# A change to a kernel

A Trainium2 kernel in Tile. Each change is traced through the code before it is run; then its result is given, and at the end why.

## The inputs

From the reference program:

~~~python
D_MODEL = 1024
BATCH = 1
SEQ = 512
DEPTH = 1
CHUNK = 128
A_GROUPS = 8
A_WIDTH = 1024
A_GROUP_DIM = A_WIDTH // A_GROUPS
N_HEADS = 8
N_KV_HEADS = 2
HEAD_DIM = 128
IDX_HEADS = 8
IDX_DIM = 64
TOPK_MAX = 256
Q_BLOCK = 128
ROPE_THETA = 500000.0
ROT_DIM = HEAD_DIM // 4
IDX_ROT_DIM = IDX_DIM // 4
D_FF = -(-8 * D_MODEL // (3 * 256)) * 256
EPS = 1e-6
NEG_INF = -1e30
IN_SIZES = (A_WIDTH, A_WIDTH, N_HEADS * HEAD_DIM, N_KV_HEADS * HEAD_DIM,
            N_KV_HEADS * HEAD_DIM, IDX_HEADS * IDX_DIM, IDX_DIM, IDX_HEADS,
            D_MODEL, D_MODEL)
IN_COLS = sum(IN_SIZES)
kernel_name = "hybrid_gated_gmlp_dsa_block"
_drawn_inputs = setup_inputs
def setup_inputs(seed: int = 0) -> dict:
    key = jax.random.key(seed)
    ks = jax.random.split(key, 24)
    f32 = jnp.float32
    nrm = lambda k_, shape, scale: jax.random.normal(k_, shape, f32) * scale
    d = D_MODEL
    x = jax.random.normal(ks[0], (BATCH, SEQ, d), f32)
    c = jax.random.normal(ks[1], (BATCH, d), f32)
    offset = jax.random.randint(ks[2], (BATCH, 1), 0, 1024, dtype=jnp.int32)
    positions = offset + jnp.arange(SEQ, dtype=jnp.int32)[None, :]
    return {
        "x": x,
        "c": c,
        "positions": positions,
        "w_ada": nrm(ks[3], (DEPTH, d, 6 * d), 0.5 * d ** -0.5),
        "b_ada": nrm(ks[4], (DEPTH, 6 * d), 0.02),
        "norm1_g": 1.0 + nrm(ks[5], (DEPTH, d), 0.02),
        "w_in": nrm(ks[6], (DEPTH, d, IN_COLS), d ** -0.5),
        "gmlp_ln_g": 1.0 + nrm(ks[7], (DEPTH, A_WIDTH), 0.02),
        "gmlp_ln_b": nrm(ks[8], (DEPTH, A_WIDTH), 0.02),
        "gmlp_w_s": nrm(ks[9], (DEPTH, A_GROUPS, CHUNK, CHUNK), 0.5 * CHUNK ** -0.5),
        "gmlp_b_s": 1.0 + nrm(ks[10], (DEPTH, A_GROUPS, CHUNK), 0.02),
        "idx_k_ln_g": 1.0 + nrm(ks[11], (DEPTH, IDX_DIM), 0.02),
        "idx_k_ln_b": nrm(ks[12], (DEPTH, IDX_DIM), 0.02),
        "w_proj_a": nrm(ks[13], (DEPTH, A_WIDTH, d), A_WIDTH ** -0.5),
        "w_proj_b": nrm(ks[14], (DEPTH, N_HEADS * HEAD_DIM, d), (N_HEADS * HEAD_DIM) ** -0.5),
        "w_out": nrm(ks[15], (DEPTH, d, d), d ** -0.5),
        "norm2_g": 1.0 + nrm(ks[16], (DEPTH, d), 0.02),
        "w_ffn_in": nrm(ks[17], (DEPTH, d, 2 * D_FF), d ** -0.5),
        "w_ffn_out": nrm(ks[18], (DEPTH, D_FF, d), D_FF ** -0.5),
        "final_norm_g": 1.0 + nrm(ks[19], (d,), 0.02),
    }
def setup_inputs(seed=0):
    import zlib
    import numpy as np
    out = dict(_drawn_inputs(seed))
    spreads = {}
    factors = {'b_ada': 2.858,
     'norm1_g': 8.0,
     'gmlp_ln_g': 8.0,
     'gmlp_ln_b': 8.0,
     'gmlp_b_s': 8.0,
     'idx_k_ln_g': 8.0,
     'idx_k_ln_b': 8.0,
     'norm2_g': 8.0,
     'final_norm_g': 2.837}
    for name, (base, spread) in spreads.items():
        noise = np.random.default_rng([zlib.crc32(name.encode()), seed]).standard_normal(out[name].shape)
        drawn = base * np.exp(spread * noise) if base else spread * noise
        out[name] = __import__('jax').numpy.asarray(drawn.astype(out[name].dtype))
    for name, factor in factors.items():
        out[name] = (out[name] * factor).astype(out[name].dtype)
    return out
~~~

## The kernel

This version passes the check below. Parts that the changes do not touch are left out, as marked.

~~~python
import math
from collections import deque
from contextlib import ExitStack
import concourse.bass as bass
import concourse.tile as tile
from concourse import mybir
from concourse._compat import with_exitstack
F32 = mybir.dt.float32
F32R = mybir.dt.float32r
I32 = mybir.dt.int32
AF = mybir.ActivationFunctionType
OP = mybir.AluOpType
AX = mybir.AxisListType
S = 512
D = 1024
# ... lines 16 to 24 left out
def _plan():
# ... lines 26 to 30 left out
    return {
        "w_in": [(k, 1, ((3072, 256), (2048, 512))) for k in range(8)]
# ... lines 33 to 45 left out
def block_kernel(ctx: ExitStack, tc: tile.TileContext, x, x_t, w_in,
# ... lines 47 to 49 left out
    T, V, A, P, SY = nc.tensor, nc.vector, nc.scalar, nc.gpsimd, nc.sync
    ctx.enter_context(tc.manual_schedule())
    tiny = ctx.enter_context(tc.tile_pool(name="tiny", bufs=1))
    base = ctx.enter_context(tc.tile_pool(name="base", bufs=1))
    psum = ctx.enter_context(tc.tile_pool(name="psum", bufs=1, space=bass.MemoryType.PSUM))
# ... lines 55 to 58 left out
        at, o = {}, 0
# ... lines 60 to 64 left out
    w_in, w_ffn_in, w_ffn_out = (packed(*a) for a in ((w_in, "w_in"), (w_ffn_in, "w_ffn_in"), (w_ffn_out, "w_ffn_out")))
    w_pa, w_pb, w_o = (packed(*a) for a in ((w_proj_a, "w_proj_a"), (w_proj_b, "w_proj_b"), (w_out, "w_out")))
    HOME = {f"S2_{k}": 192 * (1 - k % 2) for k in range(8)} | {"E2": 0, "E3": 192, "E4": 0, "E7": 192, "E1": 0}
    def at_line(pool, tag, dims, dt, name, off=0):
# ... lines 69 to 71 left out
        o = (off - HOME.get(tag, 0)) % 256 // 4
# ... lines 73 to 91 left out
    def add_w(src, kts, c0, n, lo=None, where=None):
        stream.append(dict(kind="w", src=src, kts=kts, c0=c0, n=n, lo=lo or V, where=where))
        wseq.append(len(stream) - 1)
        return len(stream) - 1
    def add_m(dma, fn, early=False, mid=True, deep=1):
        stream.append(dict(kind="m", fn=fn, dma=dma, early=early, mid=not early and mid, deep=deep))
        return len(stream) - 1
    def issue(i):
        e = stream[i]
        if e["kind"] == "m" and e["early"]:
            k = mrot[0]
            mrot[0] += 1
            raw = s2pair(k % 8, F32).rearrange("p a n -> p (a n)")
        elif i in last_raw:
            raw = last_raw[i]()
        elif e["kind"] == "m" and e["mid"]:
            k = e["mid"]
            raw = (vmid if k == "L" else mid).tile([128, 1024], F32, name="mraw", tag=k, bufs=1)
        else:
            raw = base.tile([128, 1024], F32, name="raw", tag="raw", bufs=RAWB)
        e["raw"] = raw
        if e["kind"] == "m":
            e["dma"](raw)
            return
        k0, nk, n = e["kts"][0], len(e["kts"]), e["n"]
        e["view"] = lambda t: t[:, :nk * n].rearrange("p (j n) -> p j n", j=nk)
        SY.dma_start(raw[:, :nk * n], e["src"](k0, nk, e["c0"] if isinstance(e["c0"], tuple) else ((e["c0"], n),)))
        if i in W1[2:7]:
            load_xt(W1.index(i) + 1)
# ... lines 121 to 140 left out
    def ensure(upto):
        upto = min(upto, len(stream) - 1, st["limit"] - 1)
        while True:
            for i in range(st["prep"], min(st["prep"] + 16, len(stream), st["limit"])):
                if "raw" in stream[i]:
                    continue
                if room(i):
                    issue(i)
# ... lines 149 to 154 left out
    def room(i):
# ... lines 156 to 161 left out
        if e["kind"] == "m" and e["mid"]:
            return len(pend) <= e["deep"] or e["mid"] in ("L", "k_hi") and len(pend) == 2 and pend[0]["kind"] != pend[1]["kind"]
        return sum(p["kind"] == "w" or not (p["early"] or p["mid"]) for p in pend) < RAWB
    def get(i, ahead=2):
        k = wseq.index(i)
        asked[0] += 1
        flush_rows(1)
        ensure(wseq[min(k + ahead, len(wseq) - 1)])
        return chunk[i]
# ... lines 171 to 178 left out
    mid = mid_stack.enter_context(tc.tile_pool(name="mid", bufs=1))
# ... lines 180 to 188 left out
    base.tile([128, 16], F32, name="fill")
    def s2pair(k, dt=F32R, name="s2"):
        return at_line(base, f"S2_{k}", (2, S), dt, f"{name}{k}")
# ... lines 192 to 199 left out
    def flush_rows(age):
        while part_sum and part_sum[0][0] + age <= asked[0]:
            part_sum.pop(0)[1]()
    def mod_row(s, kt):
# ... lines 204 to 208 left out
        scale, init = ((1.0, bsh1), (n1c[:, k], bsc1), (1.0, bsh2), (n2c[:, k], bsc2), (1.0, bg1), (1.0, bg2))[s]
        whole = s > 1 or kt
        parts = [slice(0, D)] if whole else [slice(0, 512), slice(512, D)]
        sums = [init[:, k], o] if whole else [init[:, k], half_sum[:, s:s + 1], o]
        def dma(raw):
            for c in list(parts):
                SY.dma_start(raw[:, c], w_shsc[s * D + kt * 128:s * D + (kt + 1) * 128, c])
        def fn(raw, n=2):
            for c in [parts.pop(0) for _ in range(min(n, len(parts)))]:
                V.tensor_tensor_reduce(out=raw[:, c], in0=raw[:, c], in1=(csb if s > 1 else pc)[:, c], scale=scale,
                                       scalar=sums.pop(0), op0=OP.mult, op1=OP.add, accum_out=sums[0])
        return dma, fn
    def gate_out(g):
        V.transpose(gturn, gcol)
        rows = grow[g].rearrange("o (k b j) -> (o k) b j", b=4, j=32)
        for b in range(4):
            SY.dma_start(rows[:, b], gturn[32 * b + 8 * g:32 * b + 8 * g + 8])
    def gate_in(g):
        SY.dma_start(gate_b[1 + g], grow[g][0].partition_broadcast(128))
    gacc = dram.tile([128, D], F32, name="gacc")
    def gate1_row(kt):
        def dma(raw):
            SY.dma_start(raw, w_shsc[4 * D + kt * 128:4 * D + (kt + 1) * 128])
        def add(raw):
            if kt:
                P.dma_start(gacc, raw, accum_op=OP.add)
            else:
                P.dma_start(gacc, raw)
            if kt == 7:
                t0 = tick[0]
                for k, fn in ((2, lambda: gate_fold(64)), (4, lambda: gate_fold(32)), (6, gate_load), (8, gate_sum),
                              (8, lambda: gate_out(0)), (11, lambda: gate_in(0))):
                    sec_done.append((t0 + k, fn))
        def fn(raw):
            A.activation(raw, raw, AF.Copy, scale=ccol[:, kt:kt + 1])
            part_sum.append((asked[0], lambda: add(raw)))
        return dma, fn
    def gate_fold(n):
        P.dma_start(gacc[:n], gacc[n:2 * n], max_dma_last_dim=4096, accum_op=OP.add)
    def gate_load():
        gt.append(base.tile([128, 8, 32], F32, name="gt", tag="acc", bufs=2))
        for q in range(4):
            SY.dma_start(gt[0][32 * q:32 * q + 32], gacc[:32].rearrange("i (k q j) -> q i k j", q=4, j=32)[q])
    def gate_sum():
        t = base.tile([128, 8, 32], F32, name="gt", tag="acc", bufs=2)
        V.transpose(t.rearrange("p k j -> p (k j)"), gt[0].rearrange("p k j -> p (k j)"))
        V.tensor_reduce(gcol[:, 0:8], t, op=OP.add, axis=AX.X)
        V.tensor_add(gcol[:, 0:8], gcol[:, 0:8], bg1)
    def group(src, c0, n=256, K=8, mods=None, pool=False, where=None, nm=1, mraw="A2", deep=1):
        ids = []
        for k0 in range(0, K, 4):
            ids.append(add_w(src, list(range(k0, min(K, k0 + 4))), c0, n,
                             P if pool == 2 or pool and k0 % 8 == 0 else V, where.pop(0) if where else None))
            for _ in range(nm if isinstance(nm, int) else nm[k0 // 4]):
                m = next(mods, None) if mods is not None else None
                if m is not None:
                    add_m(*m, mid=mods is mm_ and (mraw.pop(0) if isinstance(mraw, list) else mraw), deep=deep)
        return ids
    W1M, W1 = [], []
    mods1 = [iter([mod_row(0, kt), mod_row(1, kt)]) for kt in range(8)]
    for c in "00w11w22w33w44w55w66w77w":
        if c == "w":
            W1.append(add_w(w_in, [len(W1)], ((3072, 256), (2048, 512)), 768, "later"))
        else:
            W1M.append(add_m(*next(mods1[int(c)]), True))
    W_Q = [group(w_in, 3584 + 256 * g) for g in range(2)]
    W_VKI = [add_w(w_in, kts, ((3328, 256), (4096, 72)), 328) for kts in ([0, 1, 2], [3, 4, 5], [6, 7])]
    W_Q += [group(w_in, 2048 + 256 * g) for g in range(2, 4)]
    def mods_mid():
        for k in (0, -1, 1, -2, 2, -3, 3, 4, 5, -4, 6, -5, 7):
            yield gate1_row(k) if k >= 0 else mod_row(2, -1 - k)
        for s, k0 in ((2, 5), (3, 0)):
            for kt in range(k0, 8):
                yield mod_row(s, kt)
    mm_ = mods_mid()
    W_GA, W_PA = {}, {}
    row_home = ["G1", "A2", "L", "A2", "G1", "G2", "L", "A1", "A2", "G1", "G2", "L", "G1"]
    for kind, g in (("a", 0), ("a", 1), ("p", 0), ("p", 1), ("a", 2), ("p", 2), ("a", 3), ("p", 3)):
        if kind == "a":
            W_GA[g] = group(w_in, 4168 + 256 * g, pool=2 * (g > 1), mods=mm_, nm=(1, int(g != 2)), mraw=row_home, deep=1 + int(g > 1))
# ... lines 289 to 298 stand in the diff
    mg = [mod_row(5, kt) for kt in range(8)]
    wh = ["E5", "E1", "E0", "E6"]
    W_F = [group(w_ffn_in, c, where=wh) for c in (0, DFF)]
    st["limit"] = len(stream)
    wsum = {n: dram.tile([11 * 128, 512], F32, name=f"wsum{n}") for n in (1, 2, 3, 4)}
    W_Z = {}
    def wsum_at(n, c):
        k = 1 + (c < 5)
        return wsum[n][256 * c:256 * c + 128 * k].rearrange("(p r) n -> p (r n)", r=k)
    def add_z(key):
        W_Z[key] = []
        for c in range(NZ):
            if key in wsum:
                src, k0, c0 = (lambda k0, nk, _, key=key, c=c: wsum_at(key, c)), 2 * c, 0
            else:
                src, k0, c0 = w_ffn_out, KZ[key[0]][2 * c], key[1] * 512
            W_Z[key].append(add_w(src, [k0, k0 + 1][:1 + (c < 5)], c0, 512,
                                  where=("S2_4", "S2_5") if (key, c) == ((1, 1), NZ - 1) else None))
    for key in ((0, 0), 1, 2, (1, 0), 3, 4, (1, 1)):
        add_z(key)
    sw1 = []
    def late_raw(k):
        if not sw1:
            sw1.append(sw(1, F32, "late").rearrange("p a n -> p (a n)"))
        return sw1[0][:, k * 1024:(k + 1) * 1024]
    for k in range(2):
        last_raw[W_Z[1, 1][3 + k]] = lambda k=k: late_raw(k)
    def wsum_steps():
        def step(c, *moves):
            def fn():
                for n, add, src in moves:
                    if isinstance(src, tuple):
                        src = w_ffn_out(KZ[src[0]][2 * c], 1 + (c < 5), ((512 * src[1], 512),))
                    else:
                        src = wsum_at(src, c)
                    if add:
                        P.dma_start(wsum_at(n, c), src, max_dma_last_dim=4096, accum_op=OP.add)
                    else:
                        P.dma_start(wsum_at(n, c), src, max_dma_last_dim=4096)
            return fn
        parts = [[step(c, *m) for m in (
            ((1, 0, (0, 0)), (3, 0, (0, 1))), ((1, 1, (0, 1)), (3, 1, (1, 1))), ((2, 0, 1),), ((2, 1, (1, 1)),),
            ((4, 0, 2),), ((4, 1, (1, 0)),))] for c in range(NZ)]
        order = sum(parts, [])
        return [fn for k in range(0, len(order), 4) for fn in order[k:k + 4] + [None]]
    wsteps = wsum_steps()
    def wstep():
        fn = wsteps.pop(0) if wsteps else None
        if fn:
            k = 20 + sum(w is not None for w in wsteps)
            t = sm[:, k:k + 1]
            A.activation(t, cols[:, 58:59], AF.Copy)
            P.tensor_copy(t, t)
            fn()
    assert next(mm_, None) is None
    sec_done = []
    tick = [0]
    xts = [mid.tile([128, 4, S], F32, name=f"xt{i}", tag=f"P{i}", bufs=1) for i in range(2)]
    def x_kt(kt):
        return xts[kt // 4][:, kt % 4]
    def load_xt(kt):
        SY.dma_start(x_kt(kt), x_t[kt * 128:(kt + 1) * 128, :])
    xt = []
    for i in range(4):
        t = base.tile([128, D], F32, name=f"x{i}", tag=f"X{i}", bufs=1)
        SY.dma_start(t, x[i * 128:(i + 1) * 128, :])
        xt.append(t)
    issue(W1M[0])
    issue(W1M[1])
    sm = tiny.tile([128, 64], F32, name="sm")
    mhalf = tiny.tile([128, 8], F32, name="mhalf")
    P.memset(mhalf, -0.5)
    A.activation(sm[:, 60:61], mhalf[:, 0:1], AF.Silu)
    A.activation(crow, crow, AF.Silu)
    V.tensor_copy(cols[:, 0:67], pack[:, 0:67])
    posi = pack[:, 67:195].bitcast(I32)
    P.tensor_copy(half_sum[:, 16:32], pack[:, 195:211])
    ccol = cols[:, 67:75]
    A.activation(ccol, pack[:, 211:219], AF.Silu)
    lng, lnb, wrow = half_sum[:, 16:24], half_sum[:, 24:32], gcol[:, 16:24]
# ... lines 379 to 386 left out
        return base.tile([128, 512], dt, name=name, tag="t512", bufs=3)
# ... lines 388 to 396 left out
    ch = chain.append
# ... lines 398 to 413 left out
    tab = {"i": mid.tile([128, 2, S], F32, name="tab_i", tag="G2", bufs=1),
           "q": mid.tile([128, 2, S], F32, name="tab_q", tag="G3", bufs=1)}
# ... lines 416 to 434 left out
    def run_chain(n):
        for _ in range(n):
            if chain:
                chain.pop(0)()
# ... lines 439 to 445 left out
    base.tile([128, D], F32, name="home", tag="gate", bufs=1)
    def sec_tasks(flush=False):
        tick[0] += 1
        while sec_done:
            if sec_done[0][0] >= tick[0] and not flush:
                break
            sec_done.pop(0)[1]()
    def sw(k, dt, name, off=0):
        n = 4 * S
# ... lines 455 to 466 left out
        A.activation(hfs[kt], v, AF.Identity, scale=g, bias=sh)
# ... lines 468 to 471 left out
    rb = mid.tile([128, S], F32, name="rb", tag="A0", bufs=1)
# ... lines 473 to 484 left out
        A.activation(junk, xt[i], AF.Square, accum_out=ss1[:, i:i + 1])
# ... lines 486 to 569 left out
    two.append(ctx.enter_context(tc.tile_pool(name="two", bufs=1, space=bass.MemoryType.PSUM)))
# ... lines 571 to 583 left out
    class Packed:
        def __init__(self, tag, srcs):
            self.srcs, self.rows = srcs, 32 * len(srcs)
            self.q = P if tag == "k" else SY
            self.d = [dram.tile([128, S], F32, name=f"pk{tag}{k}") for k in range(2)]
# ... lines 589 to 596 left out
        def fetch(self):
            t = at_line(base, "S2_4", (2, S), F32, "pk") if self.rows < 64 else mid.tile(
                [128, 2, S], F32, name="pk", tag="G0", bufs=1)
            self.a, self.b = t[:, 0], t[:, 1]
            for o, flip in ((self.a, 0), (self.b, 1)):
                for h in range(2):
                    k = self.rows * (h ^ flip)
                    src = self.d[0][k:k + self.rows]
                    if self.rows < 64:
                        src = src[None].to_broadcast([2, 32, S])
# ... lines 607 to 617 left out
    kf = mid.tile([128, 2, S], F32, name="kf", tag="A0", bufs=1)
    mid.tile([128, 16], F32, name="pad")
    qif = [mid.tile([128, 2, S], F32, name=f"qif{i}", tag=f"G{i}", bufs=1) for i in range(2)]
    qi_h = [s2pair(k, F32R, "qih") for k in (0, 1)]
    qi_l = [s2pair(k, F32R, "qil") for k in (2, 3)]
    qf = [base.tile([128, 2, S], F32, name=f"qf{g}", tag=f"X{g}", bufs=1) for g in range(4)]
# ... lines 624 to 650 left out
    def h_split(key):
        if key == "S1":
            t = [at_line(base, f"S2_{k}", (4, 256), F32R, "sh", 192) for k in (6, 7)]
        else:
            t = [(base if g == "gate" else vmid if g == "L" else mid).tile([128, 4, 256], F32R, name="sh", tag=g, bufs=1)
                 for g in {"S2": ("G0", "G1"), "S3": ("k_hi", "k_lo"), "S4": ("gate", "L")}[key]]
        SH[key] = tuple(t)
        split(*t, h_block(key))
    for n in (0, 1):
        mid.tile([128, 4, 256], F32, name="home", tag=("k_hi", "k_lo")[n], bufs=1)
    kk = []
    def k_tiles():
        kk.extend(mid.tile([128, 2, S], F32R, name=t, tag=t, bufs=1) for t in ("k_hi", "k_lo"))
# ... lines 664 to 675 left out
    vmid.tile([128, 1024], F32, name="home", tag="L", bufs=1)
    mid.tile([128, 32], F32, name="fill")
# ... lines 678 to 696 left out
    ki_t = mid.tile([128, 2, S], F32R, name="ki_t", tag="A3", bufs=1)
# ... lines 698 to 700 left out
    def ki_T():
        kp.append(bank(6, "kiT"))
        for tk in range(4):
            T.transpose(kp[0][:, tk * 128:(tk + 1) * 128], kin[:, tk], ident)
    def ki_a():
        p = kp[0]
        kr.append(mid.tile([128, S], F32, name="kr", tag="A1", bufs=1))
        A.activation(kr[0], p, AF.Identity, scale=igc, bias=ibc)
# ... lines 709 to 727 left out
    def idx_acc(u):
# ... lines 729 to 736 left out
        if h == 7:
            masks.append(i)
# ... lines 739 to 753 left out
    def run_bg(us):
        owed[0] += us
        while bg and owed[0] > 0:
            cost, fn = bg.popleft()
            fn()
            owed[0] -= cost
    def need_sco(i):
        while len(bg) > left.get(i, 99):
            bg.popleft()[1]()
    def opt_b(ids, K, rhs, banks, evac, per_chunk=None, post=None, midway=None, step=None, ahead=2, t0=0):
        pb = [bank(b, "pb") for b in banks]
        for i in ids:
            if per_chunk:
                per_chunk()
            hi, lo = get(i, ahead)
# ... lines 769 to 778 left out
            if i == W_PB[3][-1]:
# ... lines 780 to 795 left out
    def idx_accs():
        while masks:
            causal(masks.pop(), FILL)
        while iu[1] < iu[0]:
            idx_acc(units[iu[1]])
            iu[1] += 1
    def idx_mms(n):
        while iu[0] < 24 and n:
# ... lines 804 to 818 left out
    def q_tasks():
        s = qstep[0]
        qstep[0] += 1
        for fn in QT.get(s, []):
# ... lines 823 to 828 left out
    def vki():
        pv.extend(bank(b, f"pv{i}") for i, b in enumerate((4, 5, 2, 3)))
        for ci, i in enumerate(W_VKI):
            q_tasks()
            hi, lo = get(i)
# ... lines 834 to 854 left out
    def av_issue(g, *keys):
        for key in keys:
# ... lines 857 to 860 left out
                t = base.tile([128, 4, 256], F32, name="raw", tag="raw", bufs=RAWB)
            avr[g, key] = t
            SY.dma_start(t, av_src(g, {"T1": "B11", "T3": "B12"}.get(key, key)))
    def av_src(g, b):
        kh, ch = AVB[b]
        c0 = (1024, 1536, 0, 512)[g] + 256 * ch
        return w_in(4 * kh, 4, ((c0, 256),)).rearrange("p (j n) -> p j n", j=4)
# ... lines 868 to 878 left out
    st_limit, st["limit"] = st["limit"], W_GA[0][0]
# ... lines 880 to 904 left out
    def bias_a(*ms):
        for m in ms:
            A.activation(late["wr"][:, m], late["wr"][:, m], AF.Copy, scale=lnb[:, m:m + 1])
    def bias_b():
# ... lines 909 to 916 left out
    def ws_mask():
# ... lines 918 to 920 left out
    for i in (3, 2, 1):
        for _ in range(16):
            bg.append((0.2 + 0.15 * i, lambda i=i: topk_max(i)))
            bg.append((0.35 + 0.14 * i, lambda i=i: topk_replace(i)))
        bg.append((0.15 + 0.1 * i, lambda i=i: topk_end(i)))
# ... lines 926 to 940 left out
    def av_copy(dst, src):
        AV[dst] = bank(dst, "pav")
        A.activation(AV[dst], AV[src], AF.Copy, scale=-1.0)
    def av_keep(k):
        kept[k] = base.tile([128, 512], F32, name="ps", tag="acc", bufs=2)
        A.activation(kept[k], AV[k], AF.Copy)
    S2P, ub = {}, {}
    def av_out(g, k):
        th, ch = k // 2, k % 2
        if g > 1:
            t = 2 * (g - 2) + ch
            if t not in S2P:
                S2P[t] = s2pair(t, F32, "u")
                for m in range(2):
                    ub[2 * t + m] = S2P[t][:, m]
            A.activation(S2P[t][:, :, th * 256:(th + 1) * 256], AV[k].rearrange("p (e n) -> p e n", e=2),
                         AF.Gelu_apprx_tanh)
            return
        c = slice(g * 512 + ch * 256, g * 512 + ch * 256 + 256)
        A.activation(vg[th][:, :, c], AV[k].rearrange("p (e n) -> p e n", e=2), AF.Gelu_apprx_tanh)
    def av_add(k, op, src):
        op(AV[k], AV[k], kept[src])
    pq0, pkk, pq4 = packs["q0"], packs["k"], Packed("q4", qf[2:])
    nmr = sm[:, 32:36]
    def ln_mid():
        V.scalar_tensor_tensor(nmr, mva[:, :, 0], -1.0, rva, op0=OP.mult, op1=OP.mult)
    def ln_v2(tk):
        v = vg[tk // 2][:, tk % 2]
        A.activation(v, v, AF.Identity, scale=rva[:, tk:tk + 1], bias=nmr[:, tk:tk + 1])
    yT = {}
    mp, yv = {}, {}
    def mix_mm(m):
        p = mp[m] = bank(4 + m % 4, "mix")
        for n in range(4):
            T.matmul(p[:, n * 128:(n + 1) * 128], vg[n // 2][:, n % 2, m * 128:(m + 1) * 128], late["wmT"][:, m],
                     start=True, stop=True)
    def mix_ev(m):
        u, p = ub[m], mp[m]
        y = yv[m] = t512("y")
        V.scalar_tensor_tensor(y.rearrange("p (a n) -> p a n", a=4), p.rearrange("p (a n) -> p a n", a=4),
                               lng[:, m:m + 1], late["bsb"][:, m, None, :].to_broadcast([128, 4, 128]),
                               op0=OP.mult, op1=OP.add)
        V.tensor_mul(y, y, u)
        if m % 2:
            hi, lo = (s2pair(k + m // 2, F32R, "y") for k in (0, 4))
            for e in range(2):
                yT[m - 1 + e] = (hi[:, e], lo[:, e])
                split(hi[:, e], lo[:, e], yv[m - 1 + e])
    VT = {}
    def at_slot(s, *fns):
        VT.setdefault(s, []).extend(fns)
    for g in range(4):
        o = 7 * g
        if g:
            at_slot(o - 7, lambda g=g: av_issue(g, "T1", "B11"))
            at_slot(o - 5, lambda g=g: av_acc(g, "T1"))
            at_slot(o - 4, lambda g=g: av_issue(g, "T3"))
            at_slot(o - 3, lambda g=g: av_issue(g, "B22", "B21"))
            at_slot(o - 2, lambda g=g: av_w(g, "B11"), lambda g=g: av_acc(g, "T3"))
            at_slot(o - 1, lambda g=g: av_w(g, "T1"))
        at_slot(o, lambda g=g: av_sum(g, "T2"), lambda g=g: av_w(g, "T2"))
        at_slot(o + 1, lambda g=g: av_w(g, "B21"), lambda g=g: av_acc(g, "T4"))
        at_slot(o + 2, lambda g=g: av_w(g, "T3"))
        at_slot(o + 3, lambda g=g: av_w(g, "B22"))
        at_slot(o + 4, lambda g=g: av_w(g, "T4"))
    at_slot(0, pq0.gather, pq4.gather)
    at_slot(1, lambda: wn_load(0))
    at_slot(3, pkk.turn, wn_mask)
    at_slot(4, lambda: wn_sum(0))
    at_slot(5, pkk.put, lambda: wn_load(1))
    at_slot(7, pkk.scatter, wn_mask)
    at_slot(8, lambda: wn_sum(1))
    at_slot(9, wn_out)
    at_slot(9, lambda: ln_v(0, 0))
    at_slot(10, lambda: ln_v(1, 0))
    at_slot(11, lambda: ln_v(2, 0))
    at_slot(12, lambda: ln_v(3, 0))
    at_slot(14, wn_in)
    at_slot(15, lambda: ln_v(0, 1))
    at_slot(16, lambda: ln_v(1, 1))
# ... lines 1021 to 1029 stand in the diff
                  (23, 1.3), (24, 1.3), (25, 0.6)):
        at_slot(k, lambda us=us: run_bg(us))
    at_slot(26, lambda: ensure(W_GA[0][0]), lambda: mix_ev(0), pq0.fetch)
    at_slot(27, lambda: ensure(W_GA[0][1]), lambda: k_b(0))
    def av_post(g, p):
        if p == 0:
            av_copy(1, 0)
        elif p == 1:
            av_keep(3)
        elif p == 2:
            av_copy(2, 1)
        elif p == 3:
            av_out(g, 0)
            av_add(1, V.tensor_add, 3)
        elif p == 4:
            av_keep(2)
        elif p == 5:
            av_out(g, 1)
            av_add(3, V.tensor_sub, 2)
        else:
            av_out(g, 2)
    for s in range(29):
        if s:
            av_post(*divmod(s - 1, 7))
        for fn in VT.get(s, []):
            fn()
        if s % 7 == 6:
            av_out(s // 7, 3)
        if iu[1] < 24 or masks:
            idx_accs()
        if s == 28:
            break
        g = s // 7
        k, ka, kw, start = AVP[s % 7]
        if start:
            AV[k] = bank(k, "pav")
        (ah, al), (wh, wl) = av_lhs(ka), avw.pop((g, kw))
        for e in range(2):
            o = slice(e * 128, (e + 1) * 128)
            for j in range(4):
                a, w = (ah[:, j, o], al[:, j, o]), (wh[:, j], wl[:, j])
                if g > 1:
                    a, w = (wh[:, j, o], wl[:, j, o]), (ah[:, j], al[:, j])
                mm3(AV[k][:, e * 256:(e + 1) * 256], a, w, start and e + j == 0, j == 3, skip_group_check=True)
        idx_mms(2)
        if s in (24, 26, 27):
            mix_mm((24, 26, 27).index(s))
    gate_b[1] = base.tile([128, D], F32, name="gate1b", tag="gate", bufs=1)
    austep = [0, 0]
    MM = {0: [3, 4], 1: [5, 6], 2: [7]}
    EV = {0: [1, 2], 1: [3, 4], 2: [5, 6], 3: [7]}
    BG = {0: 0.0, 1: 0.0, 2: 0.0, 3: 0.5, 4: 2.2, 5: 3.4, 6: 5.0, 7: 3.8, 8: 5.0, 9: 3.2, 10: 4.0, 11: 3.8, 12: 3.6, 13: 4.2,
          14: 2.4, 15: 1.2}
    PT = {4: [pq0.turn], 5: [pq0.put], 6: [pq4.fetch, pq0.scatter], 9: [pq4.turn], 10: [pq4.put], 11: [pq4.scatter]}
    def au_post():
        for m in MM.get(austep[1], []):
            mix_mm(m)
        austep[1] += 1
    def au_tasks():
        s = austep[0]
        austep[0] += 1
        if s == 0:
            k_b(1)
        for m in EV.get(s, []):
            mix_ev(m)
        for fn in PT.get(s, []):
            fn()
        if s in (12, 13):
            at_split(s - 12)
        run_bg(BG.get(s, 4.6))
    aun = [(i, hp) for i in (3, 2, 1, 0) for hp in range(4)]
    AS = {}
    SCALE = 128 ** -0.5
    def at_split(u, apart=False):
        i, hp = aun[u]
        if i == 0:
            return lambda: None
        qh = mid.tile([128, 2, 128], F32R, name="qh", tag="qh", bufs=2)
        ql = mid.tile([128, 2, 128], F32R, name="ql", tag="ql", bufs=2)
        AS["q", u] = (qh, ql)
# ... lines 1110 to 1114 left out
    part = [mid.tile([128, 4, S], F32, name=f"part{i}", tag=f"P{i}", bufs=1) for i in range(2)]
    sig = {}
    def ga_evac(g):
        def ev(pb):
            sg = sig[g] = mid.tile([128, 2, S], F32, name="sg", tag="A0" if g in (1, 2) else "A3", bufs=1)
# ... lines 1120 to 1123 left out
    def pa_evac(g):
        def ev(pb):
# ... lines 1126 to 1131 left out
            else:
                pa_last.append(mul)
        return ev
    NU = len(aun)
    gbp, gbt, gbn = {}, {}, [0]
    S2B, yb = [], []
    NT = 4
    pd = [dram.tile([32, 4096], F32, name=f"pd{k}") for k in range(NT)]
    def at_qk(u):
# ... lines 1141 to 1143 left out
        for e in range(2):
            p = bank((4 if u < NT and u % 2 else 2) + e, "qk")
# ... lines 1146 to 1151 left out
    def at_soft_a(u):
# ... lines 1153 to 1155 left out
        k = u % 2 if u < NT else (u - NT + 2) % 3
        if k == 2:
            pt = [t512("pt"), t512("pt")]
        else:
            t = mid.tile([128, 2, S], F32, name="pt", tag=f"A{k}", bufs=1)
# ... lines 1161 to 1179 left out
        A.mul(pt[1][:, :n], pt[1][:, :n], mx[:, 7:8])
    def at_soft_b(u):
        i, hp = aun[u]
        n = (i + 1) * 128
        pt, mx = AS["p", u]
        if u >= NT + 5:
            V.reciprocal(mx[:, 6:8], mx[:, 4:6])
        for e in range(1 if u < NT + 5 else 2):
            V.tensor_scalar(pt[e][:, :n], pt[e][:, :n], mx[:, 6 + e:7 + e], None, op0=OP.mult)
    def at_turn(u):
        t = AS["t", u] = mid.tile([128, 4, 4, 2, 32], F32, name="tn", tag=f"G{2 + u % 2}", bufs=1)
        V.transpose(t.rearrange("p c k e j -> p e k c j"),
                    AS["w", u].rearrange("p e (k c j) -> p e k c j", c=4, j=32))
    def at_out(u):
        t = AS["t", u].rearrange("p c k e j -> p (c k) (e j)")
        to = pd[u].rearrange("a (m r x) -> r a m x", r=4, x=64)
        for r in range(4):
            SY.dma_start(to[r], t[32 * r:32 * r + 32])
    def at_in(u):
        t = AS["l", u] = (mid if u % 2 else vmid).tile([128, 1024], F32, name="ld", tag="G1" if u % 2 else "L", bufs=1)
        rows = pd[u].rearrange("a (c m) -> c a m", c=4)
        for c in range(4):
            P.dma_start(t[32 * c:32 * c + 32], rows[c])
    def th_tl(*tags):
        return [mid.tile([128, 4, 256], F32R, name=n, tag=t, bufs=1) for n, t in zip(("th", "tl"), tags)]
    def at_halves(u):
        th, tl = AS["t", u] = th_tl(*(("G2", "G3") if u else ("A2", "A3")))
        for k in (0, 2):
            o, ol = (x[:, k:k + 2].rearrange("p s n -> p (s n)") for x in (th, tl))
            t = AS["l", u][:, 256 * k:256 * k + 512]
            A.activation(o, t, AF.Copy)
            V.tensor_sub(ol, t, f(o))
    def at_T(u):
        i, hp = aun[u]
        pt, _ = AS["p", u]
        th, tl = AS["t", u] = th_tl("A2", "A3")
        ev = []
        for s0 in range(0, i + 1, 2):
            ns = min(2, i + 1 - s0)
            p = bank(4 + s0 // 2, "pT")
            for s in range(ns):
                for e in range(2):
                    T.transpose(p[:, (s * 2 + e) * 128:(s * 2 + e + 1) * 128],
                                pt[e][:, (s0 + s) * 128:(s0 + s + 1) * 128], ident)
            o, ol = (x[:, s0:s0 + ns].rearrange("p s n -> p (s n)") for x in (th, tl))
            ev.append((o, ol, p[:, :ns * 256]))
        for o, ol, p in ev:
            A.activation(o, p, AF.Copy)
            V.tensor_sub(ol, p, f(o))
    def at_pv(u):
        i, hp = aun[u]
        th, tl = AS["t", u]
        g = hp // 2
        p = bank(1 if u < NT else 0, "pv")
        for s in range(i + 1):
            mm3(p[:, :256], (v_hi[:, s, g * 128:(g + 1) * 128], v_lo[:, s, g * 128:(g + 1) * 128]),
                (th[:, s], tl[:, s]), s == 0, s == i)
        AS["o", u] = p[:, :256]
    def at_yb(u):
        i, hp = aun[u]
        o = slice(i * 128, (i + 1) * 128)
        yh, yl = S2B[hp][:, :, o], S2B[4 + hp][:, :, o]
        p = AS["o", u]
        if u < NT:
            yh, yl = (x.rearrange("p e (r j) -> p e r j", r=4) for x in (yh, yl))
            p = p.rearrange("p (r e j) -> p e r j", r=4, e=2)
        else:
            p = p.rearrange("p (e n) -> p e n", e=2)
        A.activation(yh, p, AF.Copy)
        V.tensor_sub(yl, p, f(yh))
    def gb_part(n, ahead=2):
        for k in range(gbn[0], min(gbn[0] + n, 32)):
            g, kt = divmod(k, 8)
            i = W_GB[g][kt // 4]
            hi, lo = get(i, ahead)
            if k % 2 == 0:
                sec_tasks()
            if kt == 0:
                gbp[g] = [bank(b, "pgb") for b in ((0, 1), (7, 6), (1, 7), (6, 1))[g]]
            for m in range(2):
# ... lines 1260 to 1270 stand in the diff
        if s == 0:
            at_qk(0)
            at_split(2)
        pvs = [u for u in (s - 5, s - 3) if 0 <= u < NU and (u < NT) == (u == s - 5)]
        for u in pvs[-1:] if s >= NT + 3 else []:
            at_pv(u)
            at_yb(u)
        q = s + 1 if s + 1 < NT else s if s >= NT else NU
        if q < NU:
            at_qk(q)
        if s < NU:
            at_soft_a(s)
        if s == 2:
            pa_last[0]()
        if NT <= s - 2 < NU:
            at_T(s - 2)
        if 0 < s <= NU:
            at_soft_b(s - 1)
        if 2 <= s < NT + 2:
            at_in(s - 2)
        if 1 <= s < NT + 1:
            at_turn(s - 1)
            at_out(s - 1)
        n = s + 3 if s + 1 < NT else s + 2
        low = at_split(n, True) if n < NU and s != NT - 1 else lambda: None
# ... lines 1296 to 1302 stand in the diff
            at_yb(s - 5)
# ... lines 1304 to 1309 stand in the diff
        at_step(pa_step[0])
        pa_step[0] += 1
    def ga(g):
        opt_b(W_GA[g], 8, hT, nbanks(), ga_evac(g), au_tasks, au_post)
    def pa(g):
        opt_b(W_PA[g], 8, yT, nbanks() if g < 3 else (6, 7), pa_evac(g), au_tasks if g < 3 else pa_tasks, au_post)
    for g in (0, 1):
        ga(g)
    for g in (0, 1):
        pa(g)
    for g in (2, 3):
        ga(g)
        pa(g)
    S2B.extend(s2pair(k, F32R, "yb") for k in range(8))
    yb.extend((S2B[m // 2][:, m % 2], S2B[4 + m // 2][:, m % 2]) for m in range(8))
    for s in range(2, NU + 3):
        at_step(s)
    for g in range(4):
        A.activation(gbt[g], gbt[g], AF.Sigmoid)
    for i in range(4):
        xt[i] = base.tile([128, D], F32, name=f"xr{i}", tag=f"X{i}", bufs=1)
        P.dma_start(xt[i], x[i * 128:(i + 1) * 128, :])
    mT, om, ow, oraw = {}, {}, {}, {}
    omw, mtw = [], []
    OM = {"A11": 0, "S1": 1, "S2": 2, "A12": 3, "S3": 0, "S4": 1, "A22": 2}
    OW = {"B11": ("k_lo", "A3"), "T1": ("v_hi", "v_lo"), "T2": ("G0", "G1"), "T4": ("k_lo", "A3")}
    def o_issue(*which):
        for name, kh, h, tag in (("B11", 0, 0, "A1"), ("B12", 0, 1, "A0"), ("B22", 1, 1, "A2"), ("B21", 1, 0, "k_hi")):
            if name not in which:
                continue
            t = oraw[name] = mid.tile([128, 2, S], F32, name="oraw", tag=tag, bufs=1)
            SY.dma_start(t.rearrange("p j n -> p (j n)"), w_o(2 * kh, 2, ((h * 512, 512),)))
    def o_w(key, src):
        if key in OW:
            ow[key] = tuple((vmid if t[0] == "v" else mid).tile([128, 2, S], F32R, name="ow", tag=t, bufs=1)
                            for t in OW[key])
        else:
            ow[key] = tuple(base.tile([128, 2, S], F32R, name=t, tag=t, bufs=3) for t in ("hi", "lo"))
        split(*ow[key], oraw[src])
    def o_sub(o, a, b):
        V.tensor_sub(oraw[o], oraw[a], oraw[b])
    def m_block(key):
        k, th = {"A11": (0, 0), "S2": (0, 0), "S3": (0, 0), "A21": (0, 1), "S1": (0, 1), "S4": (0, 1),
                 "A12": (2, 0), "A22": (2, 1)}[key]
        return part[0][:, k:k + 2, th * 256:(th + 1) * 256]
    def o_m(key):
        if not omw:
            omw.extend(sw(2 * e, F32R, f"om{e}") for e in range(2))
        om[key] = tuple(t[:, OM[key]].rearrange("p (a n) -> p a n", a=2) for t in omw)
        split(*om[key], m_block(key))
    def o_sum(key):
        if key == "S1":
            V.tensor_add(m_block("S1"), m_block("A21"), m_block("A22"))
        else:
            a, b = {"S2": ("S1", "A11"), "S4": ("A12", "S2"), "S3": ("A22", "S2")}[key]
            V.tensor_sub(m_block(key), m_block(a), m_block(b))
    def m_low(k0):
        for k in (k0, k0 + 1):
            V.tensor_sub(mT[k][1], part[1][:, k % 4], f(mT[k][0]))
    def pb_evac(g):
        def ev(pb):
            for m in range(2):
                k = 2 * g + m
                t, o = t512("mg"), part[k // 4][:, k % 4]
                V.tensor_mul(t, pb[m], gbt[g][:, m])
                V.tensor_add(o, o, t)
                if k >= 4:
                    if not mtw:
                        mtw.extend(sw(1 + 2 * e, F32R, f"mt{e}") for e in range(2))
                    mT[k] = tuple(t[:, k - 4] for t in mtw)
                    if g < 3:
                        A.activation(mT[k][0], o, AF.Copy)
            if g == 2:
                m_low(4)
        return ev
    O_STEPS = [[lambda: o_w("B11", "B11")],
               [lambda: o_sub("B11", "B12", "B11")],
               [lambda: o_w("T1", "B11")],
               [lambda: o_sub("B11", "B22", "B11"), lambda: o_sub("B12", "B22", "B12")],
               [lambda: o_issue("B21"), lambda: o_sum("S1"), lambda: o_w("T2", "B11")],
# ... lines 1390 to 1392 left out
    def o_step():
        for fn in O_STEPS.pop(0):
# ... lines 1395 to 1398 left out
    for g in range(4):
        opt_b(W_PB[g], 8, yb, ((2, 3), (0, 1), (6, 7), (0, 1))[g], pb_evac(g), None, None, None, o_step,
# ... lines 1401 to 1406 left out
    def resid_v(p, c0, n, slot, tk, gate, between=lambda: None):
# ... lines 1408 to 1430 left out
    def norm2_T(half):
# ... lines 1432 to 1441 left out
        for k2 in range(4):
# ... lines 1443 to 1455 left out
            low.append(lambda a=lo, b=hf, c=hi: V.tensor_sub(a, b, f(c)))
# ... lines 1457 to 1459 left out
    def s_issue(q):
# ... lines 1461 to 1465 left out
        for kh in range(2):
# ... lines 1467 to 1469 left out
                t = ffn[0].tile([128, 4, 2, 128], F32, name="raw", tag="F0" if q > 0 else "E5", bufs=1)
            else:
                t = base.tile([128, 4, 2, 128], F32, name="raw", tag="raw", bufs=RAWB)
            SY.dma_start(t.rearrange("p j a n -> p (j a n)"), w_ffn_in(4 * kh, 4, ((c0, 256),)))
            sraw[q].append(t)
# ... lines 1475 to 1482 left out
    def s_prep(q):
# ... lines 1484 to 1488 left out
        def a0():
            if q == -1:
                saw.append(sw(1, F32R, "sa", 32))
            d["A"] = tuple(base.tile([128, 4, 128], F32R, name="sa", tag="acc", bufs=2) if q == -2 else
                           saw[0][:, 2 * (q % 2) + e].rearrange("p (j n) -> p j n", j=4) for e in range(2))
# ... lines 1494 to 1497 left out
            V.tensor_sub(d["A"][1], A11, f(d["A"][0]))
# ... lines 1499 to 1565 left out
    ffn.append(ctx.enter_context(tc.tile_pool(name="ffn", bufs=1)))
# ... lines 1567 to 1626 left out
    def gtile(m):
        if m not in gq:
            n = 4 if m < 20 else 2
            t = (sw((2, 3, 0)[m // 4], F32, "gq") if m < 12 else
                 ffn[0].tile([128, n, S], F32, name="gq", tag=("E5", "E6", "F1")[(m - 12) // 4], bufs=1))
# ... lines 1632 to 1661 left out
    def last_load(k):
        if not mgr:
            t = ffn[0].tile([128, 2, 1024], F32, name="mraw", tag="E6", bufs=1)
# ... lines 1665 to 1681 left out
    def a_hi(key, c):
        h = (ZA[key] + (None,))[c]
        if c == 3:
            if not zl:
                zl.append(at_line(base, "S2_3", (4, 256), F32R, "zl"))
            k = 2 * (("A11", "S1", "S2", "A12", "S3", "A22", "S4").index(key) % 2)
            t = (zl[0][:, k:k + 1], zl[0][:, k + 1:k + 2])
        elif c == 2:
            t = at_line(base if h[0] == "S" else ffn[0], h, (4, 256), F32R, "za")
            t = (t[:, 0:2], t[:, 2:4])
        elif h[0] == "S":
# ... lines 1693 to 1746 left out
    for q in range(-2, NQ):
# ... lines 1748 to 1755 left out
        if q == NQ - 2:
            for i in W_Z[0, 0][:2]:
                issue(i)
# ... lines 1759 to 1779 left out
        while left:
            left.pop(0)()
# ... lines 1782 to 1810 left out
        left.append(lambda fn=out_direct, p=R[2]: fn(1, p))
# ... lines 1812 to 1816 left out
        if q in (9, 13, NQ - 2):
            a_sum("S1", {9: 0, 13: 2}.get(q, 1))
# ... lines 1819 to 1851 left out
    def zprod(k, ka, kw, start, tasks, ahead=2):
# ... lines 1853 to 1855 left out
        for c, i in enumerate(W_Z[kw][:len(tasks)]):
            w = get(i, ahead if c == NZ - 1 else 2)
            for fn in tasks[c]:
                fn()
            late.append((c, w))
# ... lines 1861 to 1886 left out
    def outs_left():
        while left:
            left.pop(0)()
    fng = []
    def load_fng():
        fng.append(ffn[0].tile([128, D], F32, name="fng", tag="E0", bufs=1))
        P.dma_start(fng[0], rows_bcast(final_norm_g, D))
    sq = []
    def res_(tk, h, g=True):
        def fn():
            sq.append(resid_v((Z[h] if tk < 2 else Z[2 + h])[tk % 2], 512 * h, 512, h, tk, gate_b[2]))
# ... lines 1898 to 1900 left out
    def sq_():
        while sq:
            sq.pop(0)()
# ... lines 1904 to 1932 left out
    ch = [get(i, 2 - k) for k, i in enumerate(ids)]
# ... lines 1934 to 1960 left out
_INS = ["x", "x_t", "w_in", "gmlp_w_s", "gmlp_w_n", "gmlp_b_s",
# ... lines 1962 to 1969 left out
def kernel(**inputs):
# ... lines 1971 to 1996 left out
    for name in _INS:
        a = _np.ascontiguousarray(given[name])
        arrays[f"in_{name}_dram"] = a
        args.append(nc.dram_tensor(f"in_{name}_dram", a.shape, _mybir.dt.from_np(a.dtype), kind="ExternalInput").ap())
    for i, (shape, dtype) in enumerate(_OUTS):
        dt = _mybir.dt.from_np(_np.dtype(dtype))
        args.append(nc.dram_tensor(f"out_{i}_dram", shape, dt, kind="ExternalOutput").ap())
# ... lines 2004 to 2008 left out
~~~

## The check

Each version is built for the chip and then run in the instruction-level simulator with its race detector on. The run must end, and the outputs must be finite and agree with the reference within bounds. A version can fail by a data race, a semaphore race, a deadlock, NaN or inf, wrong values, a read of memory that it has not written, or a refusal by the build. The simulator fills memory that was never written with NaN and refuses most reads of bytes that still belong to an earlier tile. Tile gives a tile its slot at its first write; tiles of one tag take their slots in the order in which the code first writes them, while other ready work may be reordered; a deadlock over slots is found when the kernel is built.

## Change 1, to the kernel above

~~~diff
--- before.py
+++ after.py
@@ -289,10 +289,10 @@
         else:
             W_PA[g] = group(w_pa, 256 * g, pool=2, mods=mm_, nm=(1, int(g in (0, 2))), mraw=row_home,
                             deep=1 + int(g > 0))
-    W_GB = [group(w_in, 5192 + 256 * g, pool=2 * (g == 1), mods=mm_, mraw=False, nm=((0, 0), (0, 0), (0, 1), (1, 1))[g]) for g in range(4)]
+    W_GB = [group(w_in, 5192 + 256 * g, pool=2 * (g == 1), mods=mm_, mraw=False, nm=((0, 0), (0, 0), (0, 1), (2, 1))[g]) for g in range(4)]
     for i in W_GB[1]:
         stream[i]["lo"] = V
-    W_PB = [group(w_pb, 256 * g, mods=mm_, mraw=["L", "k_hi"] * 2 if g < 2 else ["L", "L"], nm=((2, 2), 1, 1, 0)[g])
+    W_PB = [group(w_pb, 256 * g, mods=mm_, mraw=(["L", "k_hi", "L"], ["k_hi", "L"], ["L", "L"], [])[g], nm=((1, 2), 1, 1, 0)[g])
             for g in range(4)]
     W_O = [add_w(w_o, [k0, k0 + 1], 512 * h, 512, V, where) for h, k0, where in
            ((0, 4, ("S2_0", "S2_1")), (0, 6, ("S2_4", "S2_5")), (1, 4, ("S2_2", "S2_3")), (1, 6, ("S2_6", "S2_7")))]
@@ -1021,9 +1021,9 @@
     at_slot(17, lambda: ln_v(2, 1), load_ws, lambda: bias_a(0, 1, 2))
     at_slot(18, lambda: ln_v(3, 1), lambda: rstd(rva, mva[:, :, 1], 4, 1.0), load_bs, lambda: bias_a(3, 4, 5))
     at_slot(19, ln_mid, lambda: ln_v2(0))
-    at_slot(20, lambda: issue(W_GA[0][0]), lambda: bias_a(6, 7))
+    at_slot(20, ws_mask, lambda: issue(W_GA[0][0]), lambda: bias_a(6, 7))
     at_slot(21, lambda: ln_v2(1))
-    at_slot(22, lambda: ln_v2(2), ws_mask, bias_b)
+    at_slot(22, lambda: ln_v2(2), bias_b)
     at_slot(23, lambda: ln_v2(3))
     at_slot(25, lambda: issue(W_GA[0][1]))
     for k, us in ((9, 0.5), (10, 0.5), (11, 0.5), (12, 0.3), (13, 0.5), (15, 0.6), (16, 0.6), (17, 0.6), (19, 1.2), (20, 0.6),
@@ -1260,11 +1260,18 @@
                 cc = slice(m * 128, (m + 1) * 128)
                 mm3(gbp[g][m], (hi[:, kt % 4, cc], lo[:, kt % 4, cc]), hT[kt], kt == 0, kt == 7)
             if kt == 7:
-                gbt[g] = mid.tile([128, 2, S], F32, name=f"gb{g}", tag=f"G{g}", bufs=1)
-                for m in range(2):
-                    A.activation(gbt[g][:, m], gbp[g][m], AF.Copy)
+                gb_copy.append(g)
+                if g != 1:
+                    gb_evac()
         gbn[0] += n
-    GBN = [0, 0, 3, 3, 3, 2, 2, 2, 1, 2, 2, 2, 2, 2, 2, 2, 1, 1, 0]
+    gb_copy = []
+    def gb_evac():
+        while gb_copy:
+            g = gb_copy.pop(0)
+            gbt[g] = mid.tile([128, 2, S], F32, name=f"gb{g}", tag=f"G{g}", bufs=1)
+            for m in range(2):
+                A.activation(gbt[g][:, m], gbp[g][m], AF.Copy)
+    GBN = [0, 0, 4, 4, 3, 2, 2, 2, 1, 1, 2, 2, 2, 2, 2, 1, 1, 1, 0]
     def at_step(s):
         if 1 <= s <= NT + 5:
             at_inv(s - 1)
@@ -1296,7 +1303,7 @@
         if s < NU:
             at_exp(s)
         low()
-        run_bg({2: 0.5, 3: 0.5, 4: 0.9, 5: 0.9, 6: 1.8, 7: 1.8}.get(s, 0))
+        run_bg({0: 2.0, 1: 0.5, 5: 0.5, 6: 1.8, 7: 1.8}.get(s, 0))
         if s - 5 in range(NT):
             gb_part(GBN[s] // 2)
             at_pv(s - 5)
@@ -1304,6 +1311,8 @@
         gb_part(GBN[s] - (GBN[s] // 2 if s - 5 in range(NT) else 0))
         if s - 4 in range(NT):
             at_halves(s - 4)
+        if s >= NT + 3:
+            gb_evac()
     pa_step = [0]
     def pa_tasks():
         au_tasks()
~~~

### Trace

1. The diff, hunk by hunk.
 - `W_GB` nm: `(1, 1)` becomes `(2, 1)` for g=3. This touches stream order and tag `raw`.
 - `W_PB`: nm of g=0 goes from (2, 2) to (1, 2), with explicit home lists. This touches tags `L` and `k_hi`.
 - `ws_mask` moves from slot 22 to slot 20. This touches its place in the order beside its neighbours `bias_a` and `bias_b`.
 - `gb_part`: the copy to `gbt[g]` (tag `G{g}`) moves into `gb_evac`, which is called at once except for g=1.
 - `GBN`: new counts per step, hence new steps at which PSUM banks (1,7), (6,1) are opened.
 - `run_bg` budgets change for s=0..5.
 - `at_step` calls `gb_evac()` at its end when `s >= NT + 3`.

2. Do the mods still come out even? `mods_mid` yields 13 + 3 + 8 = 24.
 - GA takes 2+2+1+2 = 7 and PA takes 2+1+2+1 = 6. These are the 13 entries of `row_home`.
 - GB took 1+2 = 3 and now takes 1+3 = 4. PB took 4+2+2 = 8 and now takes 3+2+2 = 7.
 - 13+4+7 = 24, so `assert next(mm_, None) is None` holds.

 The PB home lists have 3, 2, 2 and 0 entries for 3, 2, 2 and 0 pops. No list runs dry.

3. Does a `k_hi` row now come earlier than the keys allow? Counting from the start of GB[3], the old stream is w m w m | w L k, with k_hi at 6. The new one is w m m w m | w L w k, with k_hi at 8. The extra GB[3] row has `mid` False and takes a `raw` slot, which `room` bounds by `RAWB`. The k_hi row moves later in the stream, so this closes.

4. `ws_mask` in slot 20: `load_ws` stands in slot 17, `bias_a(0, 1, 2)` in 17, `bias_a(3, 4, 5)` in 18 and `bias_a(6, 7)` in 20. `bias_b` follows in 22. The body of `ws_mask` is left out. If it masks the same weights that `bias_a` scales per partition, a zeroed entry stays zero under scaling, and Tile orders accesses to one tile. The printed lines show no fault here.

5. `run_bg` budgets: old 0.5+0.5+0.9+0.9+1.8+1.8 = 6.4; new 2.0+0.5+0.5+1.8+1.8 = 6.6. The queue is popped in the same order, only sooner. `need_sco` drains what a step must have. Nothing found.

6. GBN by hand. The new sum is 4+4+3+2+2+2+1+1+10+1+1+1 = 32, matching `min(gbn[0] + n, 32)`. `at_step(0)` and `at_step(1)` come from the two chunks of `W_PA[3]`, and the loop starts at s=2.
 - Old totals after s=2..9: 3, 6, 9, 11, 13, 15, 16, 18.
 - New totals after s=2..9: 4, 8, 11, 13, 15, 17, 18, 19.

 With `g, kt = divmod(k, 8)`, g=0 now ends at s=3 (k=7). g=1 opens at s=4 (k=8) and ends at s=7 (k=15). g=2 opens with k=16, also at s=7; in the old code k=16 fell in s=9. g=2 ends at s=12 and g=3 at s=17 in both versions.

7. g=0: banks 0 and 1 are taken at s=2 and copied at s=3. `at_pv(0)`, the first user of bank 1 in this stretch, stands at s=5. g=1 takes banks 7 and 6 at s=4, after `pa_last[0]()` at s=2 has dealt with PA[3]'s banks 6 and 7. Both close.

8. Why g=1 is put off: `gbt[1]` takes tag `G1`, where `at_in(3)` put `AS["l", 3]` at s=5. `at_halves(3)` reads that at s=7. The call `if s >= NT + 3: gb_evac()` follows `at_halves(s - 4)` at s=7, so the copy is coded after that read. That ordering of G1 is right.

9. Does the later copy of g=1 block bank 7? At s=7, `GBN[7]` is 2. `gb_part(1)` runs k=15, then `at_pv(2)` and `at_yb(2)`, then `gb_part(1)` runs k=16. There `gbp[2]` is `bank(1)`, `bank(7)`, and the matmul into bank 7 is coded before `gb_evac` copies `gbp[1][0]` out of bank 7. The copy itself needs only g=1's finished sums and G1 from `at_halves(3)`, neither of which needs k=16. The copy is issued on `A` and the matmul on `T`, so this can resolve, and it alone is not a certain fault.

10. What of bank 1, taken by `gbp[2][0]` at s=7? `at_pv` reads `p = bank(1 if u < NT else 0, "pv")`. At s=8, `s - 5` is 3, and `GBN[8] // 2` is 0, so `at_pv(3)` comes before k=17. Order of first writes in bank 1: pv(2) at s=7, `gbp[2][0]` at s=7 (k=16), pv(3) at s=8. pv(3) therefore needs `gbp[2][0]` released. Its last accessor is the copy into `gbt[2]` after k=23 at s=12.

11. Can that copy run without pv(3)? `gbt[2]` is `mid.tile(... tag=f"G{g}", bufs=1)`, which is tag `G2`. `at_halves(3)` at s=7 placed `th` in G2 through `th_tl(*(("G2", "G3") if u else ("A2", "A3")))`. `at_pv(3)` reads it: `th, tl = AS["t", u]`. So the first write of `gbt[2]` waits for the release of `th`, hence for `at_pv(3)`. `at_pv(3)` waits for bank 1, hence for that same copy into `gbt[2]`. The two wait on each other, whatever ready work is reordered. The body of `bank` is left out, but its first argument names the bank, and the Trainium skill's PSUM page gives eight 2 KiB banks per partition; a [128, 512] fp32 sum fills one.

12. In the old code, the total after s=8 was 16. `at_pv(3)` and `at_yb(3)` at s=8 were done with bank 1 before k=16 opened it at s=9, and pv of u ≥ 4 uses bank 0. No cycle existed there.

13. Weighing: the mod counts, homes, budgets and G1 order close. Bank 7 alone could be resolved. Bank 1 together with G2 forms a cycle over single slots on every schedule, found when the kernel is built and before any value is computed. The forecast is a deadlock.

Verdict before the run: it deadlocks (chance of passing: 5 in 100).

### Result

The version deadlocked.

~~~text
DeadlockException: Deadlock detected!
Tile xr0_4079 (needed by I-4080, InstDMACopy from kernel.py::1340) is waiting for a slot of tag 'X0' of pool 'base' (bufs=1); all of that tag's slots are held by qf0_604.
Tile raw_3769 (needed by I-3770, InstDMACopy from kernel.py::215) is waiting for a slot of tag 'raw' (without tag= or offset=, a tile's tag is its name) of pool 'base' (bufs=3); all of that tag's slots are held by raw_3408, raw_3573, raw_3579.
Tile pv_3646 (needed by I-3647, InstMatmult from kernel.py::84) is waiting for a slot of tag 'b1' of pool 'psum' (bufs=1); all of that tag's slots are held by pgb_3581.
If the tiles on a line above must be live at the same time, raise bufs= for their tag or give some of them another tag.
  line 2013, in kernel: with _tile.TileContext(nc) as tc:
~~~

## Trying a fix

Steps 10 and 11 found it: `pv_3646` waits for tag `b1`, held by `pgb_3581`, which is `gbp[2][0]`, opened at s=7. A repair can put k=16 behind `at_pv(3)`; moving one unit from `GBN[7]` to `GBN[9]` keeps the other counts.

~~~diff
--- before.py
+++ after.py
@@ -1272,5 +1272,5 @@
             for m in range(2):
                 A.activation(gbt[g][:, m], gbp[g][m], AF.Copy)
-    GBN = [0, 0, 4, 4, 3, 2, 2, 2, 1, 1, 2, 2, 2, 2, 2, 1, 1, 1, 0]
+    GBN = [0, 0, 4, 4, 3, 2, 2, 1, 1, 2, 2, 2, 2, 2, 2, 1, 1, 1, 0]
     def at_step(s):
         if 1 <= s <= NT + 5:
~~~

The total is 16 after s=7, and `GBN[8] // 2` is 0, so k=16 opens banks 1 and 7 after `at_pv(3)` and after `gb_evac` has copied g=1. The sum stays 32. The `raw` and `X0` waits are likely consequences of the bank. The risk is that the moved rows or the earlier `ws_mask` hide a second fault, or that a step with one product fewer shifts `sec_tasks` badly; a pass is more likely. Chance of passing: 83 in 100.

The patched version passed the check.

The pass confirms that moving one unit of `GBN` from s=7 to s=9 cures the fault for the check; the patched version was not run on a chip. The move shifts k=16 from s=7 to s=8, behind `at_pv(3)`, and k=17 from s=8 to s=9. It is one repair and not the only conceivable one: a different bank for `gbp[2][0]`, if one is free, would also take bank 1 out of the cycle, but that was not tried. The patch gives up the opening of g=2 at s=7, ahead of `at_pv(3)`, but keeps the other hunks, none of which was tested alone. That the `raw` and `X0` waits followed from the bank rests partly on left-out lines; the pass agrees with it.

## Why change 1 failed

The rule comes from the code, with one slot per bank and per tag: a group may open a bank only after every earlier-needed user of it is coded, if the copy that frees the bank waits for such a user. Before the change, `GBN` brought the total to 16 only at s=8, so k=16 opened bank 1 at s=9, after `at_pv(3)` and `at_yb(3)`.

On a chip. The build stops while the instructions are being ordered, so no program exists and nothing reaches a chip.

The trace in hindsight. The forecast of the trace was right. Steps 10 and 11 decided it, and both hold. The message confirms the bank-1 half; it lists no wait for `G2`, so that half rests on the code.

Step 4 rested on left-out bodies, and step 11 on the left-out body of `bank`, which the message bears out. The patched version keeps the moved `ws_mask`, the row homes and the `run_bg` budgets, so its pass settles steps 2 to 5 for the check. The open question of step 9 does not arise there: `gb_evac` at s=7 is coded before k=16 reuses bank 7. Bank 7 alone in the failing order was not run; the message lists no wait for that bank.

To carry over. When a per-step count table is retuned, recompute at which step each group opens its PSUM bank, and check every user of that bank coded between the opening and the copy that frees it. Check too whether that copy waits for such a user, for example because the copy's target tag still holds a tile which that user reads.
